# A change to a kernel

A Trainium2 kernel in raw Bass. Each change is traced through the code before it is run; then its result is given, and at the end why.

## The inputs

From the reference program:

~~~python
D_MODEL = 2048
BATCH = 1
SEQ = 256
DEPTH = 1
DEC_BATCH = 8
DEC_SEQ = 8
PAST_LEN = 2048
PAGE_SIZE = 128
N_HEADS_ATTN = 8
HEAD_DIM_QK = 64
HEAD_DIM_V = 2 * HEAD_DIM_QK
ATTN_WIDTH = N_HEADS_ATTN * HEAD_DIM_V
CONV_WIDTH = D_MODEL - ATTN_WIDTH
CONV_GROUPS = 8
CONV_KERNEL = 31
D_FF = 5632
D_PLE = 256
Q_BLOCK = 128
RMS_EPS = 1e-6
LN_EPS = 1e-5
NEG_INF = -1e30
QK_COLS = N_HEADS_ATTN * 2 * HEAD_DIM_QK
IN_COLS = 2 * QK_COLS + ATTN_WIDTH + 2 * CONV_WIDTH
POOL_NUM, POOL_DEN = 5, 4
kernel_name = "hymba_diffattn_conformer_step"
~~~

The reference program's inputs, by name, type and shape:

~~~text
x_prompt: float32 [1, 256, 2048]
x_sample: float32 [8, 8, 2048]
cache_k: float32 [1, 160, 128, 8, 128]
cache_v: float32 [1, 160, 128, 8, 128]
state_conv: float32 [1, 8, 30, 1024]
page_table: int32 [8, 16]
p_prompt: float32 [1, 1, 256, 256]
p_sample: float32 [1, 8, 8, 256]
g_ffn1: float32 [1, 2048]
w_ffn1_gate: float32 [1, 2048, 5632]
w_ffn1_up: float32 [1, 2048, 5632]
w_ffn1_down: float32 [1, 5632, 2048]
g_mix: float32 [1, 2048]
w_in: float32 [1, 2048, 5120]
lambda_q1: float32 [1, 64]
lambda_k1: float32 [1, 64]
lambda_q2: float32 [1, 64]
lambda_k2: float32 [1, 64]
g_subln: float32 [1, 128]
w_dw: float32 [1, 31, 1024]
b_dw: float32 [1, 1024]
g_conv_norm: float32 [1, 1024]
b_conv_norm: float32 [1, 1024]
w_out: float32 [1, 2048, 2048]
g_ffn2: float32 [1, 2048]
w_ffn2_gate: float32 [1, 2048, 5632]
w_ffn2_up: float32 [1, 2048, 5632]
w_ffn2_down: float32 [1, 5632, 2048]
g_ple: float32 [1, 2048]
w_ple_gate: float32 [1, 2048, 2048]
w_ple_proj: float32 [1, 256, 2048]
g_final: float32 [2048]
~~~

## The kernel

This version passes the check below. Parts that the changes do not touch are left out, as marked.

~~~python
from contextlib import ExitStack
import numpy as np
import concourse.bass as bass
from concourse import mybir
F32 = mybir.dt.float32
F32R = mybir.dt.float32r
I32 = mybir.dt.int32
ALU = mybir.AluOpType
ACT = mybir.ActivationFunctionType
AX = mybir.AxisListType
P = 128
D = 2048
SEQ = 256
NB = 8
TS = 8
NTOK = SEQ + NB * TS
KD = D // P
DFF = 5632
FPC = 4
CHUNKS = DFF // P // FPC
HEADS = 8
QD = 64
PAGE = 128
PAST = 2048
PAGES = PAST // PAGE
NPOOL = 160
TAPS = 31
HIST = TAPS - 1
TAP_STEPS = TAPS + 1
PLE_K = 2
RMS_EPS = 1e-6
LN_EPS = 1e-5
LAM_INIT = 0.2
MASKED = -1e32
SLAB = 16
RAW = 4
FFN_SLABS = 12
N_FFN = CHUNKS * FFN_SLABS
N_IN = 40
N_PRE = 8
N_WIN = N_IN - N_PRE
RING = 5
WBUF = 3
GROUPS = PAGES // 4
LAG = 2
FIRST_VALUES = GROUPS * LAG
QUARTERS = GROUPS * (NB + LAG)
POOL_TAPS = (27,) * 7 + (16,)
TAPPED = [sum(POOL_TAPS[:c]) for c in range(9)]
RESTED = [sum(TAPS - n + 1 for n in POOL_TAPS[:c]) for c in range(9)]
S_FFN1 = 0
S_IN = S_FFN1 + N_FFN
S_OUT = S_IN + N_PRE
S_FFN2 = S_OUT + KD
S_PLE = S_FFN2 + N_FFN
N_PLE = 2 + KD
SLABS_ALL = S_PLE + N_PLE
Y_PIECES = ((0, 2), (2, 5), (5, 9), (9, 13), (13, 16))
KV_SLOTS = PAGES // 2
N_KEYS = NB * TS
KCOLS = PAST + NB * TS
EV0 = 4
G_FFN1, G_MIX, G_FFN2, G_PLE, G_FINAL = (KD * i for i in range(5))
G_CN = KD * 5
B_CN = G_CN + 8
G_SUB = B_CN + 8
N_VEC = G_SUB + 1
CONV_AT = (10, 13, 16, 18, 21, 23, 26, 29)
MEAN_AT = tuple(t + 5 for t in CONV_AT)
TAPS_AT = tuple(tuple(range(max(CONV_AT[c] + 2, MEAN_AT[c - 1] if c else 0), MEAN_AT[c])) for c in range(8))
def tile_at(times, t):
    return times.index(t) if t in times else None
def taps_at(t):
    for c, quarters in enumerate(TAPS_AT):
        if t in quarters:
            n, i = len(quarters), quarters.index(t)
            first, end = TAPS * i // n, TAPS * (i + 1) // n
            cuts = [first + (end - first) * k // 5 for k in (0, 2, 3, 5)]
            return c, list(zip(cuts, cuts[1:])), i == n - 1
    return None
HEAD_AT = (11, 13, 16, 18, 21, 23, 26, 28)
def head_at(t):
    return HEAD_AT.index(t) if t in HEAD_AT else None
V_AT = {8: (0,), 9: (1,), 10: (2,), 11: (3,), 12: (4, 5), 13: (6,), 14: (7,)}
def slabs_at(t):
    if t < 8:
        return (t,)
    value, gate = tile_at(CONV_AT, t), tile_at(CONV_AT, t - 1)
    conv = (16 + 2 * value,) if value is not None else (17 + 2 * gate,) if gate is not None else ()
    return conv + tuple(8 + j for j in V_AT.get(t, ()))
PROC = [k for t in range(QUARTERS) for k in slabs_at(t)]
PROC_AT = {k: p for p, k in enumerate(PROC)}
assert sorted(PROC) == list(range(N_WIN))
def splits_at(t):
    return slabs_at(t)[1:] + slabs_at(t + 1)[:1] if t >= 8 else slabs_at(t + 1)[:1]
def ring_order():
    order = [("S", 0)]
    for t in range(QUARTERS):
        it, q = divmod(t, GROUPS)
        b = it - LAG
        if it < NB:
            order += [("K", KV_SLOTS * it + 2 * q + e) for e in range(2)]
        coming = splits_at(t)
        order += [("S", k) for k in coming[:1]]
        if t == QUARTERS - 2:
            order.append(("O", 0))
        if b >= 0:
            order += [("V", KV_SLOTS * b + 2 * q + e) for e in range(2)]
        order += [("S", k) for k in coming[1:]]
    return order
def score_order():
    order = [(b, q) for b in range(2) for q in range(GROUPS)] + [(b, "new") for b in range(2)]
    return order + [(b, g) for b in range(2, NB) for g in (*range(GROUPS), "new")]
SCORE_AT = {what: n for n, what in enumerate(score_order())}
ORDER = ring_order()
RING_AT = {what: n for n, what in enumerate(ORDER)}
OUT_SLOT = (1, 2, 3, 0)
assert RING_AT["O", 0] % RING == OUT_SLOT[0]
TURN_AT = {0: 0, 1: 1, "new": 2, 2: 3, 3: 4}
PARTS = 5
QBUF = 3
def hymba_step(nc, x_t, slabs_ffn1, slabs_in, slabs_out, slabs_ffn2, slabs_ple, k_pool, v_pool, pages,
               state_ext, p_t, vecs, dw, lams, y_t, k_t, v_tok, conv_p, conv_s):
    ctx = ExitStack()
    with ctx:
        arena_bytes = nc.sbuf_bytes_remaining - 64
        start = nc.sbuf_base
        arena_bytes -= arena_bytes % 64
        ctx.enter_context(nc.sbuf_tensor("arena", [P, arena_bytes // 4], F32))
        start = (start + 31) // 32 * 32
        at = [start]
        def place(name, shape, dt=F32, offset=None):
            size = int(np.prod(shape[1:])) * 4
            size = (size + 31) // 32 * 32
            if offset is None:
                offset = at[0]
                at[0] += size
            assert offset + size <= start + arena_bytes, (name, offset + size - start, arena_bytes)
            return nc.alloc_sbuf_tensor_at(name, shape, dt, offset=offset)
        h_at = at[0]
        h = place("h", [P, KD, NTOK])
        h_keep = nc.dram_tensor("h_keep", (P, KD, NTOK), F32, kind="Internal").ap()
        x_at = at[0]
        x_hi = place("x_hi", [P, KD, NTOK], F32R)
        x_lo = place("x_lo", [P, KD, NTOK], F32R)
        raw = [place(f"raw{i}", [P, SLAB * P]) for i in range(RAW)]
        w_at = at[0]
        w_hi = [place(f"w_hi{i}", [P, SLAB, P], F32R) for i in range(2)]
        w_lo = [place(f"w_lo{i}", [P, SLAB, P], F32R) for i in range(2)]
        mid_at = at[0]
        mid_hi = place("mid_hi", [P, FPC, NTOK], F32R)
        mid_lo = place("mid_lo", [P, FPC, NTOK], F32R)
        qk_at = at[0]
        qT = place("qT", [P, HEADS, NTOK])
        kT = place("kT", [P, HEADS, NTOK])
        v_at = at[0]
        vtok = place("vtok", [P, 3, HEADS * P])
        u_p = place("u_p", [P, 8, HIST + SEQ])
        u_s = place("u_s", [P, 8, NB, HIST + TS])
        oT = qT
        sig = [place(f"sig{i}", [P, NTOK]) for i in range(2)]
        tmp = [place(f"tmp{i}", [P, NTOK]) for i in range(2)]
        gated = place("gated", [P, NTOK])
        ssq = place("ssq", [P, NTOK])
        rms = ssq
        rinv = place("rinv", [P, NTOK])
        ident = place("ident", [P, P])
        ones = place("ones", [P, P])
        vec = place("vec", [P, N_VEC])
        wdw = place("wdw", [P, 8, TAPS + 1])
        eps = place("eps", [P, 2])
        slope_s = place("slope_s", [P, 1])
        odd_i = place("odd_i", [P, 1], I32)
        odd = place("odd", [P, 1])
        lam_row = place("lam_row", [1, 4, QD], offset=mid_at)
        lam_s = place("lam_s", [1, 8])
        neglam = place("neglam", [P, 1])
        g_sub8 = place("g_sub8", [P, 1])
        page_row = place("page_row", [1, NB * PAGES], I32)
        l_part = [place(f"l_part{i}", [P, 5]) for i in range(2)]
        l_sum = place("l_sum", [P, 1])
        l_inv = [place(f"l_inv{i}", [P, 1]) for i in range(2)]
        g_max = [place(f"g_max{i}", [P, 5]) for i in range(2)]
        g_top = place("g_top", [P, 5])
        neg_max = place("neg_max", [P, 1])
        e_bias = [place(f"e_bias{i}", [P, 5]) for i in range(2)]
        off_tab = place("off_tab", [P, 5])
        head_max = place("head_max", [P, 2, 2])
        head_sum = place("head_sum", [P, 2, 2])
        head_inv = place("head_inv", [P, 2, 2])
        head_c1 = place("head_c1", [P, 2])
        et_at = at[0]
        ET = [place(f"ET{i}", [P, 4, P]) for i in range(2)]
        ET_new = [place(f"ET_new{i}", [P, P]) for i in range(2)]
        wT_p = place("wT_p", [P, 3 * P])
        head_sq = place("head_sq", [P, SEQ])
        y_c = place("y_c", [P, NTOK])
        y_odd = place("y_odd", [P, SEQ])
        tap_s = [place(f"tap_s{i}", [P, NB, TS]) for i in range(2)]
        y_rest = place("y_rest", [P, NB, TS])
        y_s0 = place("y_s0", [P, NB, TS])
        x2_hi = place("x2_hi", [P, KD, NTOK], F32R, offset=qk_at)
        x2_lo = place("x2_lo", [P, KD, NTOK], F32R, offset=v_at)
        S = [place(f"S{i}", [P, KCOLS], offset=h_at + 4 * KCOLS * i) for i in range(2)]
        S_p = place("S_p", [P, 2, 3 * P], offset=h_at + 2 * KCOLS * 4)
        ring = raw + [place("raw4", [P, SLAB * P], offset=w_at + 3 * 4 * SLAB * P)]
        wh_at = [w_at + 4 * SLAB * P * i for i in (0, 2, 1)]
        wh_hi = [place(f"wh_hi{i}", [P, 8, P], F32R, offset=o) for i, o in enumerate(wh_at)]
        wh_lo = [place(f"wh_lo{i}", [P, 8, P], F32R, offset=o + 4 * 8 * P) for i, o in enumerate(wh_at)]
        def region(offset, end):
            cur = [offset]
            def put(name, shape, dt=F32):
                t = place(name, shape, dt, offset=cur[0])
                cur[0] += (int(np.prod(shape[1:])) * 4 + 31) // 32 * 32
                assert cur[0] <= end, name
                return t
            return put
# ... lines 218 to 243 left out
        bank = [ctx.enter_context(nc.psum_tensor(f"bank{i}", [P, 512], F32)) for i in range(8)]
        NORM = bank[7]
        K_BANK, T_BANK, E_BANK = bank[0], bank[2], bank[3]
        O_BANK = (bank[4], bank[1])
        D_BANK, G_BANK, H_BANK = bank[5], bank[6], bank[7]
        STATS = E_BANK[:, 2 * N_KEYS:2 * N_KEYS + NTOK]
        def sem(name):
            return ctx.enter_context(nc.semaphore(name))
# ... lines 252 to 314 left out
        comb_mm = sem("comb_mm")
        o_done = sem("o_done")
        h_scored = sem("h_scored")
        hs_done = sem("hs_done")
# ... lines 319 to 356 left out
        N_SMALL = 2
        def E(s):
            return s + 1 + EV0
        X_FFN1, X_IN, X_FFN2, X_PLE = (KD * i for i in range(4))
        X_OF = {0: X_FFN1, 1: X_IN, 2: X_FFN2, 3: X_PLE}
        GAINS = {0: G_FFN1, 1: G_MIX, 2: G_FFN2, 3: G_PLE}
        X_BUF = {0: (x_hi, x_lo), 1: (x_hi, x_lo), 2: (x2_hi, x2_lo), 3: (x_hi, x_lo)}
        OUT_ORDER = list(range(HEADS, KD)) + list(range(HEADS))
        S_PARTS = ((SEQ, NTOK - TS), (NTOK - TS, NTOK))
        XO = {"conv_a": 1, "heads_a": 2, "conv_b": 3, "sample_a": 4, "sample_b": 5}
        FIRST_USE = {HEADS + 4: "conv_b", 0: "sample_b"}
        def ring_full(what):
            n = RING_AT[what]
            return n % RING, 16 * (n // RING + 1)
        def window(b, head):
            flat = Qb[b % QBUF][:, :, :].rearrange("p h n -> p (h n)")
            at = 64 * (head // 2) + 16 * (head % 2)
            return flat[:, at:at + 32]
# ... lines 375 to 377 left out
            def slab(src, idx, s, slot, wait):
                if wait == "split":
                    sp.wait_ge(w_lo_done, s - RAW + 1)
                sp.dma_start(raw[slot][:, :], src[idx, :, :]).then_inc(raw_in[slot], 16)
# ... lines 382 to 398 left out
            def numbers(at):
                return [sp.value_load(page_row[0:1, 2 * at + e:2 * at + e + 1], min_val=0, max_val=NPOOL - 1)
                        for e in range(2)]
            def two_pages(pool, pages_, slot):
                for e, page in enumerate(pages_):
                    sp.dma_start(ring[slot][:, 1024 * e:1024 * e + 1024],
                                 pool[bass.ds(page, 1), :, :].rearrange("o p n -> (o p) n")
                                 ).then_inc(ring_in[slot][e], 16)
# ... lines 407 to 478 left out
                def add(n, u):
                    pool.wait_ge(sq_done, KD * norm + n + 1)
                    pool.wait_ge(ssq_done, KD * norm + n)
                    nc.gpsimd.tensor_tensor(ssq[:, :], ssq[:, :], tmp[u][:, :], ALU.add).then_inc(ssq_done, 1)
# ... lines 483 to 549 left out
                def spread(k):
                    return wdw[:, c, k:k + 1].unsqueeze(2).to_broadcast([P, NB, TS])
# ... lines 552 to 582 left out
        def _(act):
            def split_half(e):
                act.wait_ge(raw_in[0] if e else half_in, 16)
                src = raw[0][:, :].rearrange("p (k n) -> p k n", n=P)
                nc.scalar.copy(w_hi[0][:, 8 * e:8 * e + 8, :], src[:, 8 * e:8 * e + 8, :]
                               ).then_inc(w_hi_done if e else half_hi, 1)
            def split_next(base, i4, j):
                n = j + 1
                act.wait_ge(raw_in[n % 4], 16 * (base // 4 + i4 + n // 4 + 1))
                act.wait_ge(slab_done, base + 4 * i4 + j)
                nc.scalar.copy(w_hi[n % 2][:, :, :], raw[n % 4][:, :].rearrange("p (k n) -> p k n", n=P)
                               ).then_inc(w_hi_done, 1)
            def square(norm, n, buf):
                act.wait_ge(h_done, KD * norm + n + 1)
                if norm or n >= 2:
                    act.wait_ge(ssq_done, KD * norm + n - 1)
                nc.scalar.activation(tmp[buf][:, :], h[:, bass.ds(n, 1), :].rearrange("p o n -> p (o n)"),
                                     ACT.Square).then_inc(sq_done, 1)
            def root(norm):
                act.wait_ge(norm_mm, norm + 1)
                nc.scalar.activation(rms[:, :], NORM[:, 0:NTOK], ACT.Sqrt, bias=eps[:, 0:1],
                                     scale=1.0 / D).then_inc(rms_done, 1)
            def upper(norm, n):
                nc.scalar.activation(X_BUF[norm][0][:, bass.ds(n, 1), :].rearrange("p o n -> p (o n)"),
                                     h[:, bass.ds(n, 1), :].rearrange("p o n -> p (o n)"), ACT.Copy,
                                     scale=vec[:, bass.ds(GAINS[norm] + n, 1)]).then_inc(x_hi_done, 1)
            def squares(norm, d):
                for q in range(4):
                    square(norm, 4 * d + q, q % 2)
            def ffn_chunk(base, i, f_base, lag=None, norm_in=None, norm=None):
                s0 = base + FFN_SLABS * i
                def sigmoid(j):
                    if j < 8 and j % 2 == 0:
                        f = j // 2
                        act.wait_ge(gated_done, f_base + FPC * i + f + 1)
                        nc.scalar.activation(sig[f % 2][:, :], gated[:, :], ACT.Sigmoid).then_inc(sig_done, 1)
# ... lines 619 to 639 left out
            def ffn(base, f_base, norm, lag):
                ffn_chunk(base, 0, f_base, lag=lag, norm_in=norm - 1)
                with act.Fori(1, CHUNKS - 1) as i:
                    ffn_chunk(base, i, f_base)
                ffn_chunk(base, CHUNKS - 1, f_base, norm=norm)
# ... lines 645 to 662 left out
            def exp_tables():
                nc.scalar.preload_act_table_set("natural_log_exp_and_others")
            def sigmoid_tables():
                nc.scalar.preload_act_table_set("sigmoid_and_others")
            def half_up(n):
                slot, full = ring_full(("S", PROC[n // 2]))
                e = n % 2
                act.wait_ge(ring_in[slot][e], full)
                if n < WBUF:
                    act.wait_ge(slab_done, S_OUT - 1 if n < 2 else S_OUT)
                else:
                    act.wait_ge(half_mm, n - WBUF + 1)
                nc.scalar.copy(wh_hi[n % WBUF][:, :, :],
                               ring[slot][:, 1024 * e:1024 * e + 1024].rearrange("p (k n) -> p k n", n=P)
                               ).then_inc(wh_done, 1)
            def v_copy(j):
                act.wait_ge(v_turned, j + 1)
                nc.scalar.copy(vtok[:, :, P * j:P * j + P],
                               E_BANK[:, 0:3 * P].rearrange("p (a n) -> p a n", n=P)
                               ).then_inc(vtok_done, 1)
# ... lines 683 to 686 left out
                for g in groups:
                    cols = slice(512 * g, 512 * g + 512) if g < 4 else slice(PAST, KCOLS)
                    nc.scalar.activation(S[b % 2][:, cols], S[b % 2][:, cols], ACT.Exp,
                                         bias=e_bias[b % 2][:, g:g + 1],
                                         accum_out=l_part[b % 2][:, g:g + 1]).then_inc(exped, 1)
            def copy_ET(b, g):
                act.wait_ge(turned, PARTS * b + TURN_AT[g] + 1)
                if g == "new":
                    if b >= 2:
                        act.wait_ge(new_weighed, b - 1)
                    nc.scalar.copy(ET_new[b % 2][P - N_KEYS:P, :], T_BANK[P - N_KEYS:P, 0:P]).then_inc(et_done, 1)
                else:
                    if GROUPS * b + g >= 2:
                        act.wait_ge(v_used, KV_SLOTS * b + 2 * g - 2)
                    nc.scalar.copy(ET[g % 2][:, :, :], T_BANK[:, :].rearrange("p (a n) -> p a n", n=P)
                                   ).then_inc(et_done, 1)
            def out_read(b):
                act.wait_ge(v_used, KV_SLOTS * b + KV_SLOTS)
                act.wait_ge(new_weighed, b + 1)
                act.wait_ge(l_done, b + 1)
                if b:
                    act.wait_ge(comb_mm, b)
                nc.scalar.activation(O_n[:, :, :], O_BANK[b % 2][:, 0:2 * P].rearrange("p (s d) -> p s d", d=P),
                                     ACT.Copy, scale=l_inv[b % 2][:, :]).then_inc(o_read, 1)
            def head_exps(hd):
                act.wait_ge(h_maxed, 2 * hd + 2)
                for m in range(2):
                    nc.scalar.activation(S_p[:, m, 0:P], S_p[:, m, 0:P], ACT.Exp,
                                         bias=head_max[:, 0, m:m + 1], accum_out=head_sum[:, 0, m:m + 1])
                for m in range(2):
                    e = nc.scalar.activation(S_p[:, m, P:3 * P], S_p[:, m, P:3 * P], ACT.Exp,
                                             bias=head_max[:, 1, m:m + 1], accum_out=head_sum[:, 1, m:m + 1])
                e.then_inc(h_exped, 1)
            def head_copy(hd):
                act.wait_ge(h_turned, hd + 1)
                if hd:
                    act.wait_ge(h_pv, hd)
                nc.scalar.copy(wT_p[:, :], G_BANK[:, 0:3 * P]).then_inc(h_wT, 1)
            def head_out(hd):
                act.wait_ge(h_pv, hd + 1)
                if hd:
                    act.wait_ge(sub_done, hd)
                nc.scalar.activation(head_sq[:, :], H_BANK[:, 0:SEQ], ACT.Square).then_inc(sub_sqd, 1)
                nc.scalar.copy(oT[:, hd, 0:SEQ], H_BANK[:, 0:SEQ]).then_inc(h_o, 1)
            def head_root(hd):
                act.wait_ge(sub_mm, hd + 1)
                nc.scalar.activation(head_sq[:, :], G_BANK[:, 0:SEQ], ACT.Ln, bias=eps[:, 0:1],
                                     scale=1.0 / P).then_inc(sub_log, 1)
                act.wait_ge(sub_log, hd + 1)
                nc.scalar.activation(head_sq[:, :], head_sq[:, :], ACT.Exp, scale=-0.5).then_inc(sub_r, 1)
            def conv_square(c):
                act.wait_ge(ln_d, c + 1)
                nc.scalar.activation(sig[1][:, :], tmp[1][:, :], ACT.Square).then_inc(ln_sq, 1)
            def conv_root(c):
                act.wait_ge(var_mm, c + 1)
                if c:
                    act.wait_ge(ln_z, c)
                nc.scalar.activation(rms[:, :], STATS, ACT.Ln, bias=eps[:, 1:2],
                                     scale=1.0 / P).then_inc(ln_log, 1)
                act.wait_ge(ln_log, c + 1)
                nc.scalar.activation(rms[:, :], rms[:, :], ACT.Exp, scale=-0.5).then_inc(ln_r, 1)
            def conv_sigmoid(c):
                act.wait_ge(ln_z, c + 1)
                nc.scalar.activation(sig[1][:, :], tmp[1][:, :], ACT.Sigmoid, bias=vec[:, B_CN + c:B_CN + c + 1]
                                     ).then_inc(ln_sig, 1)
            def glu_sigmoid(c):
                act.wait_ge(conv_read, 2 * c + 2)
                if c:
                    act.wait_ge(u_done, c)
                nc.scalar.activation(sig[0][:, :], gated[:, :], ACT.Sigmoid).then_inc(glu_sig, 1)
            def sample_square(part):
                act.wait_ge(o_done, (NB - 1, NB)[part])
                c0, c1 = S_PARTS[part]
                nc.scalar.activation(s_norm[part][:, :, :], oT[:, :, c0:c1], ACT.Square).then_inc(s_sqd, 1)
            def sample_root(part, out):
                act.wait_ge(s_mm, part + 1)
                n = HEADS * (S_PARTS[part][1] - S_PARTS[part][0])
                flat = s_norm[part][:, :, :].rearrange("p h n -> p (h n)")
                nc.scalar.activation(flat, out[:, 0:n], ACT.Ln, bias=eps[:, 0:1], scale=1.0 / P).then_inc(s_log, 1)
                act.wait_ge(s_log, part + 1)
                nc.scalar.activation(flat, flat, ACT.Exp, scale=-0.5).then_inc(s_r, 1)
            def conv_upper(c0, c1, name):
                act.wait_ge(half_mm, 2 * N_WIN)
                act.wait_ge(ln_done, c1)
                nc.scalar.copy(x_hi[:, HEADS + c0:HEADS + c1, 0:SEQ], u_p[:, c0:c1, 0:SEQ])
                nc.scalar.copy(x_hi[:, HEADS + c0:HEADS + c1, SEQ:NTOK].rearrange("p k (s t) -> p k s t", t=TS),
                               u_s[:, c0:c1, :, 0:TS]).then_inc(xo_hi, 1)
            def heads_upper(h0, h1, name):
                act.wait_ge(half_mm, 2 * N_WIN)
                act.wait_ge(sub_done, h1)
                nc.scalar.copy(x_hi[:, h0:h1, 0:SEQ], oT[:, h0:h1, 0:SEQ]).then_inc(xo_hi, 1)
            def sample_upper(part, name):
                c0, c1 = S_PARTS[part]
                act.wait_ge(s_done, part + 1)
                nc.scalar.copy(x_hi[:, 0:HEADS, c0:c1], oT[:, :, c0:c1]).then_inc(xo_hi, 1)
            def slab_upper(j):
                act.wait_ge(raw_in[OUT_SLOT[j]], 16 * (S_OUT // 4 + 1))
                act.wait_ge(half_mm, 2 * N_WIN)
                if j:
                    act.wait_ge(v_used, KV_SLOTS * NB)
                nc.scalar.copy(w_hi[j][:, :, :], raw[OUT_SLOT[j]][:, :].rearrange("p (k n) -> p k n", n=P)
                               ).then_inc(w_hi_done, 1)
            exp_tables()
            half_up(0)
            half_up(1)
            for t in range(FIRST_VALUES):
                for k in splits_at(t):
                    half_up(2 * PROC_AT[k])
                    half_up(2 * PROC_AT[k] + 1)
            exp_scores(0, (0, 1, 4, 2, 3))
            for t in range(FIRST_VALUES, QUARTERS - GROUPS):
                it, q = divmod(t, GROUPS)
                b = it - LAG
                value, gate, glued = (tile_at(CONV_AT, t - n) for n in range(3))
                meant, scaled_c, swished = (tile_at(MEAN_AT, t - n) for n in range(3))
                begun_head, turned_head, ended_head = head_at(t), head_at(t - 1), head_at(t - 2)
                first = [2 * PROC_AT[k] + e for k in splits_at(t)[:1] for e in range(2)]
                second = [2 * PROC_AT[k] + e for k in splits_at(t)[1:] for e in range(2)]
                if q == 0 and b >= 2:
                    out_read(b - 1)
                if first:
                    half_up(first[0])
                copy_ET(b, q)
                if t - 1 in V_AT:
                    v_copy(V_AT[t - 1][-1])
                if t == FIRST_VALUES + 7:
                    out_read(0)
                if turned_head is not None:
                    head_exps(turned_head)
                if ended_head is not None:
                    head_out(ended_head)
                exp_scores(it - 1, ((0,), (1, 4), (2,), (3,))[q])
                if meant is not None:
                    conv_square(meant)
                if ended_head is not None:
                    head_root(ended_head)
                if first:
                    half_up(first[1])
                if q == 1:
                    copy_ET(b, "new")
                if turned_head is not None:
                    head_copy(turned_head)
                if gate is not None or scaled_c is not None:
                    sigmoid_tables()
                    if scaled_c is not None:
                        conv_sigmoid(scaled_c)
                    if gate is not None:
                        glu_sigmoid(gate)
                    exp_tables()
                if len(V_AT.get(t, ())) == 2:
                    v_copy(V_AT[t][0])
                if meant is not None:
                    conv_root(meant)
                for n in second:
                    half_up(n)
                if t == 32:
                    conv_upper(0, 4, "conv_a")
                if t == 33:
                    heads_upper(0, HEADS, "heads_a")
            b = NB - 1
            out_read(b - 1)
            copy_ET(b, 0)
            copy_ET(b, 1)
            copy_ET(b, "new")
            conv_upper(4, 8, "conv_b")
            copy_ET(b, 2)
            sample_square(0)
            slab_upper(0)
            copy_ET(b, 3)
            sample_root(0, G_BANK)
            sample_upper(0, "sample_a")
            out_read(b)
            sample_square(1)
            sample_root(1, H_BANK)
            sample_upper(1, "sample_b")
            slab_upper(1)
            def out_tile(i, j):
                n = 4 * i + j + 1
                if n in (2, 3):
                    act.wait_ge(raw_in[OUT_SLOT[n]], 16 * (S_OUT // 4 + 1))
                    act.wait_ge(slab_done, S_OUT + n - 1)
                    nc.scalar.copy(w_hi[n % 2][:, :, :], raw[OUT_SLOT[n]][:, :].rearrange("p (k n) -> p k n", n=P)
                                   ).then_inc(w_hi_done, 1)
                elif n > 3:
                    split_next(S_OUT, i, j)
                act.wait_ge(h_done, KD * 2 + 4 * i + j + 1)
                upper(2, 4 * i + j)
                square(2, 4 * i + j, j % 2)
            act.wait_ge(stored, 16 * 3)
            for n in range(KD):
                out_tile(n // 4, n % 4)
            act.wait_ge(p_in, 16)
            nc.scalar.copy(p_hi[:, :, :], p_raw[:, :, :]).then_inc(p_hi_done, 1)
            ffn(S_FFN2, 44, 3, 0)
            for j in range(2):
                split_next(S_PLE, 0, j)
                if j == 0:
                    squares(3, 3)
            def scaled(n):
                act.wait_ge(h_done, KD * 4 + n + 1)
                nc.scalar.activation(h_g[:, bass.ds(n, 1), :].rearrange("p o n -> p (o n)"),
                                     h[:, bass.ds(n, 1), :].rearrange("p o n -> p (o n)"), ACT.Copy,
                                     scale=vec[:, bass.ds(G_FINAL + n, 1)]).then_inc(hg_done, 1)
            def gates(i, first, last):
                s0 = S_PLE + 2 + 4 * i
                def gate(j):
                    act.wait_ge(evacuated, E(s0 + j))
                    nc.scalar.activation(sig[j % 2][:, :], gated[:, :], ACT.Sigmoid).then_inc(sig_done, 1)
                for j in range(4):
                    n = j + 3
                    if not (last and j == 3):
                        act.wait_ge(raw_in[n % 4], 16 * (S_PLE // 4 + i + n // 4 + 1))
                        act.wait_ge(slab_done, s0 + j)
                        nc.scalar.copy(w_hi[n % 2][:, :, :], raw[n % 4][:, :].rearrange("p (k n) -> p k n", n=P)
                                       ).then_inc(w_hi_done, 1)
                    if first and j == 1:
                        root(3)
                        gate(0)
                    elif not (first and j == 0):
                        square(4, 4 * i + j - 1, (j - 1) % 2)
                    if first and j == 1:
                        square(4, 0, 0)
                    if not (first and j == 0):
                        gate(j)
                        if not (last and j == 3):
                            scaled(4 * i + j - 1)
            gates(0, True, False)
            with act.Fori(1, 3) as i:
                gates(i, False, False)
            gates(3, False, True)
            exp_tables()
            square(4, KD - 1, 1)
            scaled(KD - 2)
            scaled(KD - 1)
            act.wait_ge(norm_mm, 5)
            nc.scalar.activation(rms[:, :], NORM[:, 0:NTOK], ACT.Ln, bias=eps[:, 0:1], scale=1.0 / D
                                 ).then_inc(rms_done, 1)
            act.wait_ge(rms_done, 5)
            nc.scalar.activation(rinv[:, :], rms[:, :], ACT.Exp, scale=-0.5).then_inc(r_done, 1)
        @block.vector
        def _(dve):
            vt = nc.vector
            def split_next(base, i4, j):
                n = j + 1
                dve.wait_ge(w_hi_done, base + 4 * i4 + j + 2)
                split(n)
            def split(n):
                vt.tensor_tensor(w_lo[n % 2][:, :, :], raw[n % 4][:, :].rearrange("p (k n) -> p k n", n=P),
                                 w_hi[n % 2][:, :, :].bitcast(F32), ALU.subtract).then_inc(w_lo_done, 1)
            def split_half(e):
                src = raw[0][:, :].rearrange("p (k n) -> p k n", n=P)
                dve.wait_ge(w_hi_done if e else half_hi, 1)
                vt.tensor_tensor(w_lo[0][:, 8 * e:8 * e + 8, :], src[:, 8 * e:8 * e + 8, :],
                                 w_hi[0][:, 8 * e:8 * e + 8, :].bitcast(F32), ALU.subtract
                                 ).then_inc(w_lo_done if e else half_lo, 1)
            def tile_of(t, n):
                return t[:, bass.ds(n, 1), :].rearrange("p o n -> p (o n)")
            def lower(norm, n):
                hi, lo = X_BUF[norm]
                dve.wait_ge(x_hi_done, X_OF[norm] + n + 1)
                vt.scalar_tensor_tensor(out=tile_of(lo, n), in0=tile_of(h, n),
                                        scalar=vec[:, bass.ds(GAINS[norm] + n, 1)],
                                        in1=tile_of(hi, n).bitcast(F32), op0=ALU.mult, op1=ALU.subtract
                                        ).then_inc(x_done, 1)
            def invert(norm):
                dve.wait_ge(rms_done, norm + 1)
                vt.reciprocal(rinv[:, :], rms[:, :]).then_inc(r_done, 1)
                dve.wait_ge(r_done, norm + 1)
# ... lines 955 to 1008 left out
            def ffn(base, f_base, norm, lag):
                ffn_chunk(base, 0, f_base, lag=lag, norm_in=norm - 1)
                with dve.Fori(1, CHUNKS - 1) as i:
                    ffn_chunk(base, i, f_base)
                ffn_chunk(base, CHUNKS - 1, f_base, norm=norm)
# ... lines 1014 to 1033 left out
            def query_tile(i, j):
                dve.wait_ge(slab_done, S_IN + 4 * i + j + 1)
                vt.scalar_tensor_tensor(out=tile_of(qT, 4 * i + j), in0=bank[j][:, 0:NTOK], scalar=QD ** -0.5,
                                        in1=rinv[:, :], op0=ALU.mult, op1=ALU.mult).then_inc(evacuated, 1)
# ... lines 1038 to 1110 left out
            def out_store(b):
                dve.wait_ge(comb_mm, b + 1)
                at = N_KEYS * (b % 2)
                vt.tensor_copy(oT[:, :, SEQ + TS * b:SEQ + TS * b + TS].rearrange("p (j s) q -> p s j q", s=2),
                               E_BANK[:, at:at + N_KEYS].rearrange("p (s j q) -> p s j q", s=2, q=TS)
                               ).then_inc(o_done, 1)
            def read_k(j):
                dve.wait_ge(half_mm, 2 * PROC_AT[j] + 2)
                vt.tensor_tensor(kT[:, j, :], (G_BANK if j % 2 else D_BANK)[:, 0:NTOK], rinv[:, :], ALU.mult
                                 ).then_inc(k_read, 1)
            def read_v(j):
                dve.wait_ge(half_mm, 2 * PROC_AT[8 + j] + 2)
                if j:
                    dve.wait_ge(v_turned, j)
                vt.tensor_tensor(v_buf[:, :], E_BANK[:, 0:NTOK], rinv[:, :], ALU.mult).then_inc(v_read, 1)
            def read_value(c):
                dve.wait_ge(half_mm, 2 * PROC_AT[16 + 2 * c] + 2)
                vt.tensor_tensor(tmp[0][:, :], D_BANK[:, 0:NTOK], rinv[:, :], ALU.mult).then_inc(conv_read, 1)
            def read_gate(c):
                dve.wait_ge(half_mm, 2 * PROC_AT[17 + 2 * c] + 2)
                vt.tensor_tensor(gated[:, :], D_BANK[:, 0:NTOK], rinv[:, :], ALU.mult).then_inc(conv_read, 1)
# ... lines 1132 to 1144 left out
                def w(k):
                    return wdw[:, c, k:k + 1]
                def u(k):
                    return u_p[:, c, k:k + SEQ]
# ... lines 1149 to 1160 left out
            def conv_center(c):
                dve.wait_ge(mean_mm, c + 1)
                if c:
                    dve.wait_ge(ln_done, c)
                vt.scalar_tensor_tensor(out=tmp[1][:, :], in0=STATS, scalar=-1.0 / P, in1=y_c[:, :],
                                        op0=ALU.mult, op1=ALU.add).then_inc(ln_d, 1)
            def conv_scale(c):
                dve.wait_ge(ln_r, c + 1)
                vt.scalar_tensor_tensor(out=tmp[1][:, :], in0=tmp[1][:, :], scalar=vec[:, G_CN + c:G_CN + c + 1],
                                        in1=rms[:, :], op0=ALU.mult, op1=ALU.mult).then_inc(ln_z, 1)
# ... lines 1171 to 1204 left out
            def head_scale(hd):
                dve.wait_ge(sub_r, hd + 1)
                dve.wait_ge(h_o, hd + 1)
                o = oT[:, hd, 0:SEQ]
                vt.scalar_tensor_tensor(out=o, in0=o, scalar=g_sub8[:, :], in1=head_sq[:, :],
                                        op0=ALU.mult, op1=ALU.mult).then_inc(sub_done, 1)
            def sample_scale(part):
                c0, c1 = S_PARTS[part]
                dve.wait_ge(s_r, part + 1)
                vt.scalar_tensor_tensor(out=oT[:, :, c0:c1], in0=oT[:, :, c0:c1], scalar=g_sub8[:, :],
                                        in1=s_norm[part][:, :, :], op0=ALU.mult, op1=ALU.mult).then_inc(s_done, 1)
# ... lines 1216 to 1234 left out
            def sample_added(c):
                dve.wait_ge(s_tapped, TAPPED[c + 1])
                dve.wait_ge(s_rest, RESTED[c + 1] - 1)
                ys = y_c[:, SEQ:NTOK].rearrange("p (s t) -> p s t", t=TS)
                vt.tensor_tensor(ys, y_s[c % 2][:, :, :], y_rest[:, :, :], ALU.add).then_inc(s_rest, 1)
            def heads_lower(h0, h1, name):
                dve.wait_ge(xo_hi, XO[name])
                vt.tensor_tensor(x_lo[:, h0:h1, 0:SEQ], oT[:, h0:h1, 0:SEQ],
                                 x_hi[:, h0:h1, 0:SEQ].bitcast(F32), ALU.subtract).then_inc(xo_lo, 1)
            def sample_lower(part, name):
                c0, c1 = S_PARTS[part]
                dve.wait_ge(xo_hi, XO[name])
                vt.tensor_tensor(x_lo[:, 0:HEADS, c0:c1], oT[:, :, c0:c1], x_hi[:, 0:HEADS, c0:c1].bitcast(F32),
                                 ALU.subtract).then_inc(xo_lo, 1)
            def slab_lower(j):
                dve.wait_ge(w_hi_done, S_OUT + j + 1)
                vt.tensor_tensor(w_lo[j][:, :, :], raw[OUT_SLOT[j]][:, :].rearrange("p (k n) -> p k n", n=P),
                                 w_hi[j][:, :, :].bitcast(F32), ALU.subtract).then_inc(w_lo_done, 1)
# ... lines 1253 to 1255 left out
            dve.wait_ge(h_kept, 16)
            for t in range(FIRST_VALUES):
                it, q = divmod(t, GROUPS)
                if t < 7:
                    read_scores(it, q)
# ... lines 1261 to 1270 left out
            dve.wait_ge(consts, 2)
            for t in range(FIRST_VALUES, QUARTERS - GROUPS):
                it, q = divmod(t, GROUPS)
                b = it - LAG
                value, gate, glued = (tile_at(CONV_AT, t - n) for n in range(3))
                meant, scaled_c, swished = (tile_at(MEAN_AT, t - n) for n in range(3))
                begun_head, turned_head, ended_head = head_at(t), head_at(t - 1), head_at(t - 2)
                first = [2 * PROC_AT[k] + e for k in splits_at(t)[:1] for e in range(2)]
                second = [2 * PROC_AT[k] + e for k in splits_at(t)[1:] for e in range(2)]
                new_scores = q == GROUPS - 1 and it < NB
                double = len(V_AT.get(t, ())) == 2
                tapped_c, ranges, ends = taps_at(t) or (None, (), False)
                if meant is not None:
                    sample_added(meant)
                if t - 1 in V_AT:
                    read_v(V_AT[t - 1][-1])
                if scaled_c is not None:
                    conv_scale(scaled_c)
# ... lines 1289 to 1316 left out
                if double:
                    read_v(V_AT[t][0])
                for n in second[:1]:
                    half_low(n)
# ... lines 1321 to 1415 left out
        def _(pe):
            mm = nc.tensor.matmul
            def three(out, w2, t, xh, xl, start, stop):
                mm(out, w_hi[w2][:, t, :], xh, start=start, stop=False)
                mm(out, w_hi[w2][:, t, :], xl, start=False, stop=False)
                return mm(out, w_lo[w2][:, t, :], xh, start=False, stop=stop)
# ... lines 1422 to 1431 left out
            def sum_features(norm):
                pe.wait_ge(ssq_done, KD * norm + KD)
                mm(NORM[:, 0:NTOK], ones[:, :], ssq[:, :], start=True, stop=True).then_inc(norm_mm, 1)
# ... lines 1435 to 1460 left out
            def ffn(base, f_base, norm, lag):
                ffn_chunk(base, 0, f_base, norm, lag)
                with pe.Fori(1, CHUNKS) as i:
                    ffn_chunk(base, i, f_base, norm, lag)
# ... lines 1465 to 1479 left out
            def pages_of(slot):
                return ring[slot][:, :].rearrange("p (g h k) -> p g h k", g=2, h=HEADS)
            def arrived(what):
                slot, full = ring_full(what)
                for e in range(2):
                    pe.wait_ge(ring_in[slot][e], full)
                return pages_of(slot)
# ... lines 1487 to 1495 left out
            def k_slab(j):
                if j >= 2:
                    pe.wait_ge(k_read, j - 1)
                for e in range(2):
                    half_of(2 * PROC_AT[j] + e, (G_BANK if j % 2 else D_BANK)[:, 0:NTOK])
            def v_half(j, e):
                if e == 0 and j:
                    pe.wait_ge(vtok_done, j)
                half_of(2 * PROC_AT[8 + j] + e, E_BANK[:, 0:NTOK])
            def conv_half(k, e):
                if e == 0:
                    c, gate = divmod(k - 2 * HEADS, 2)
                    if c == 0 and not gate:
                        pe.wait_ge(k_read, HEADS)
                    else:
                        pe.wait_ge(conv_read, 2 * c + gate)
                half_of(2 * PROC_AT[k] + e, D_BANK[:, 0:NTOK])
            def any_half(k, e):
                if k < 2 * HEADS:
                    v_half(k - HEADS, e)
                else:
                    conv_half(k, e)
            def v_turn(j):
                pe.wait_ge(v_read, j + 1)
                for a, t0 in enumerate((0, P, NTOK - P)):
                    e = nc.tensor.transpose(E_BANK[:, P * a:P * a + P], v_buf[:, t0:t0 + P], ident[:, :])
                e.then_inc(v_turned, 1)
            def score(b, q):
                if q == 0:
                    pe.wait_ge(qb_ready, 2 * b + 2)
                if SCORE_AT[b, q]:
                    pe.wait_ge(s_read, SCORE_AT[b, q])
                for e2 in range(2):
                    keys = arrived(("K", KV_SLOTS * b + 2 * q + e2))
                    for odd_head in range(2):
                        for j in range(4):
                            head = 2 * j + odd_head
                            e = mm(K_BANK[32 * j:32 * j + 32, 256 * e2:256 * e2 + 256], window(b, head),
                                   keys[:, :, head, :], start=odd_head == 0, stop=odd_head == 1)
                    e.then_inc(k_used, 1)
            def score_new(b):
                pe.wait_ge(s_read, SCORE_AT[b, "new"])
                pe.wait_ge(k_read, HEADS)
                for odd_head in range(2):
                    for j in range(4):
                        head = 2 * j + odd_head
                        e = mm(K_BANK[32 * j:32 * j + 32, 0:N_KEYS], window(b, head), kT[:, head, SEQ:NTOK],
                               start=odd_head == 0, stop=odd_head == 1)
                e.then_inc(new_scored, 1)
            def turn(b, g):
                n = PARTS * b + TURN_AT[g]
                pe.wait_ge(exped, n + 1)
                if n:
                    pe.wait_ge(et_done, n)
                if g == "new":
                    e = nc.tensor.transpose(T_BANK[:, 0:P], S[b % 2][:, KCOLS - P:KCOLS], ident[:, :])
                else:
                    for i in range(4):
                        at = 512 * g + P * i
                        e = nc.tensor.transpose(T_BANK[:, P * i:P * i + P], S[b % 2][:, at:at + P], ident[:, :])
                e.then_inc(turned, 1)
            def weigh(b, g):
                if g == 0 and b >= 2:
                    pe.wait_ge(o_read, b - 1)
                pe.wait_ge(et_done, PARTS * b + TURN_AT[g] + 1)
                for e2 in range(2):
                    values = arrived(("V", KV_SLOTS * b + 2 * g + e2))
                    for i in range(2):
                        first = g == 0 and e2 == 0 and i == 0
                        last = g == 3 and e2 == 1 and i == 1
                        for j in range(4):
                            e = mm(O_BANK[b % 2][32 * j:32 * j + 32, 0:2 * P], ET[g % 2][:, 2 * e2 + i, 32 * j:32 * j + 32],
                                   values[:, i, 2 * j:2 * j + 2, :], start=first, stop=last, skip_group_check=True)
                    e.then_inc(v_used, 1)
            def weigh_new(b):
                pe.wait_ge(et_done, PARTS * b + TURN_AT["new"] + 1)
                pe.wait_ge(vtok_done, HEADS)
                for j in range(4):
                    e = mm(O_BANK[b % 2][32 * j:32 * j + 32, 0:2 * P], ET_new[b % 2][P - N_KEYS:P, 32 * j:32 * j + 32],
                           vtok[P - N_KEYS:P, 2, 2 * P * j:2 * P * j + 2 * P], start=False, stop=False,
                           skip_group_check=True)
                e.then_inc(new_weighed, 1)
            def combine(b):
                pe.wait_ge(o_read, b + 1)
                pe.wait_ge(ln_log, sum(m < GROUPS * max(b + 1 + LAG, 2 * LAG) for m in MEAN_AT))
                if b == 0:
                    pe.wait_ge(cchain, 20)
                if b >= 2:
                    pe.wait_ge(o_done, b - 1)
                for odd_head in range(2):
                    at = N_KEYS * (b % 2) + 32 * odd_head
                    e = mm(E_BANK[:, at:at + 32], O_n[:, odd_head, :],
                           comb[:, odd_head, :, :].rearrange("p j q -> p (j q)"), start=True, stop=True)
                e.then_inc(comb_mm, 1)
            def head_scores(hd):
                if hd == 0:
                    pe.wait_ge(k_read, HEADS)
                    pe.wait_ge(cchain, 6)
                else:
                    pe.wait_ge(sub_log, hd)
                    pe.wait_ge(h_o, hd)
                for m, out in enumerate((G_BANK, H_BANK)):
                    rows = slice(QD * m, QD * m + QD)
                    for cols, keys_n, qs in ((0, P, 0), (P, 2 * P, P)):
                        e = mm(out[:, cols:cols + keys_n], qT[rows, hd, qs:qs + P], kT[rows, hd, 0:keys_n],
                               start=True, stop=True)
                e.then_inc(h_scored, 1)
            def head_turn(hd):
                pe.wait_ge(h_w, hd + 1)
                for i in range(3):
                    e = nc.tensor.transpose(G_BANK[:, P * i:P * i + P], S_p[:, 0, P * i:P * i + P], ident[:, :])
                e.then_inc(h_turned, 1)
            def head_values(hd):
                pe.wait_ge(h_wT, hd + 1)
                pe.wait_ge(vtok_done, hd + 1)
                v = [vtok[:, t, P * hd:P * hd + P] for t in range(2)]
                mm(H_BANK[:, 0:P], v[0], wT_p[:, 0:P], start=True, stop=True)
                mm(H_BANK[:, P:2 * P], v[0], wT_p[:, P:2 * P], start=True, stop=False)
                mm(H_BANK[:, P:2 * P], v[1], wT_p[:, 2 * P:3 * P], start=False, stop=True).then_inc(h_pv, 1)
            def head_sum(hd):
                pe.wait_ge(sub_sqd, hd + 1)
                mm(G_BANK[:, 0:SEQ], ones[:, :], head_sq[:, :], start=True, stop=True).then_inc(sub_mm, 1)
            def conv_mean(c):
                pe.wait_ge(tapped, TAP_STEPS * c + TAP_STEPS)
                pe.wait_ge(s_rest, RESTED[c + 1])
                pe.wait_ge(vtok_done, HEADS)
                if c:
                    pe.wait_ge(ln_log, c)
                    pe.wait_ge(o_done, MEAN_AT[c] // GROUPS - LAG)
                mm(STATS, ones[:, :], y_c[:, :], start=True, stop=True).then_inc(mean_mm, 1)
            def conv_var(c):
                pe.wait_ge(ln_sq, c + 1)
                mm(STATS, ones[:, :], sig[1][:, :], start=True, stop=True).then_inc(var_mm, 1)
            def sample_sum(part, out):
                pe.wait_ge(s_sqd, part + 1)
                sq = s_norm[part][:, :, :].rearrange("p h n -> p (h n)")
                mm(out[:, 0:HEADS * (S_PARTS[part][1] - S_PARTS[part][0])], ones[:, :], sq, start=True, stop=True
                   ).then_inc(s_mm, 1)
            for t in range(FIRST_VALUES):
                if t == 7:
                    k_slab(t)
                score(*divmod(t, GROUPS))
                if t < 7:
                    k_slab(t)
            score_new(0)
            score_new(1)
            for t in range(FIRST_VALUES, QUARTERS - GROUPS):
                it, q = divmod(t, GROUPS)
                b = it - LAG
                value, gate, glued = (tile_at(CONV_AT, t - n) for n in range(3))
                meant, scaled_c, swished = (tile_at(MEAN_AT, t - n) for n in range(3))
                begun_head, turned_head, ended_head = head_at(t), head_at(t - 1), head_at(t - 2)
                slabs = slabs_at(t)
                if it < NB:
                    score(it, q)
                if q == 0 and b >= 2:
                    combine(b - 1)
                turn(b, q)
                if t - 1 in V_AT:
                    v_turn(V_AT[t - 1][-1])
                if ended_head is not None:
                    head_values(ended_head)
                if slabs:
                    any_half(slabs[0], 0)
                    if ended_head is not None:
                        head_sum(ended_head)
                if meant is not None:
                    conv_mean(meant)
                if slabs:
                    any_half(slabs[0], 1)
                if q == GROUPS - 1 and it < NB:
                    score_new(it)
                if t == FIRST_VALUES + 7:
                    weigh_new(0)
                    weigh_new(1)
                weigh(b, q)
                if ended_head is not None and not slabs:
                    head_sum(ended_head)
                if begun_head is not None:
                    head_scores(begun_head)
                if turned_head is not None:
                    head_turn(turned_head)
                if q == 1:
                    turn(b, "new")
                if q == 2 and b >= 2:
                    weigh_new(b)
                if len(V_AT.get(t, ())) == 2:
                    v_turn(V_AT[t][0])
                if meant is not None:
                    conv_var(meant)
                if t == FIRST_VALUES + 7:
                    combine(0)
                if len(slabs) == 2:
                    for e in range(2):
                        any_half(slabs[1], e)
            b = NB - 1
            combine(b - 1)
            turn(b, 0)
            turn(b, 1)
            weigh(b, 0)
            turn(b, "new")
            turn(b, 2)
            weigh(b, 1)
            weigh_new(b)
            turn(b, 3)
            sample_sum(0, G_BANK)
            weigh(b, 2)
            weigh(b, 3)
            for j in range(4):
                pe.wait_ge(w_lo_done, S_OUT + j + 1)
                if j == 0:
                    pe.wait_ge(s_read, PARTS * NB)
                    pe.wait_ge(xo_lo, XO["conv_a"])
                elif j == 2:
                    pe.wait_ge(et_done, PARTS * NB)
                for n, k in enumerate(OUT_ORDER):
                    if j == 0:
                        if n == 2:
                            combine(NB - 1)
                        if k in FIRST_USE:
                            pe.wait_ge(xo_lo, XO[FIRST_USE[k]])
                        if n == 6:
                            sample_sum(1, H_BANK)
                    e = three(bank[j][:, 0:NTOK], j % 2, k, x_hi[:, k, :], x_lo[:, k, :], n == 0, n == KD - 1)
                e.then_inc(slab_done, 1)
            with pe.Fori(1, 4) as i:
                for j in range(4):
                    pe.wait_ge(evacuated, E(S_OUT + 4 * i + j - 4))
                    dense(S_OUT + 4 * i + j, j, j, order=OUT_ORDER)
            ffn(S_FFN2, 44, 2, 0)
            pe.wait_ge(p_done, 1)
            for t in range(2):
                pe.wait_ge(w_lo_done, S_PLE + t + 1)
                for q in range(8):
                    if t:
                        pe.wait_ge(proj_read, q + 1)
                    elif q % 4 == 0:
                        pe.wait_ge(evacuated, E(S_PLE - 2 + q // 4))
                    for k in range(PLE_K):
                        e = three(bank[q][:, 0:NTOK], t % 2, PLE_K * q + k, p_hi[:, k, :], p_lo[:, k, :],
                                  k == 0, k == PLE_K - 1)
                    if q < 7:
                        e.then_inc(proj_mm, 1)
                e.then_inc(slab_done, 1)
            for j in range(4):
                pe.wait_ge(proj_read, 8 + j + 1)
                dense(S_PLE + 2 + j, j, j, x_base=X_PLE if j == 0 else None)
                if j == 0:
                    pe.wait_ge(proj_read, 16)
                    sum_features(3)
            with pe.Fori(1, 4) as i:
                for j in range(4):
                    s = S_PLE + 2 + 4 * i + j
                    pe.wait_ge(evacuated, E(s - 4))
# ... lines 1750 to 1754 left out
def blocks(w, rows, cols):
    return w.reshape(rows, P, cols, P).transpose(0, 2, 1, 3)
def as_slab(b):
    return np.ascontiguousarray(np.moveaxis(b, -3, -2)).reshape(*b.shape[:-3], P, SLAB * P)
# ... lines 1759 to 1767 left out
def per_tile(v):
    return v.reshape(-1, P).T
def kernel(**inp):
# ... lines 1771 to 1774 left out
    def feature_major(prompt, sample, tiles):
        t = np.concatenate([prompt.reshape(SEQ, -1), sample.reshape(ns, -1)], 0)
        return np.ascontiguousarray(t.T.reshape(tiles, P, NTOK).transpose(1, 0, 2))
# ... lines 1778 to 1810 left out
    args = {k: nc.dram_tensor(k, v.shape, mybir.dt.from_np(v.dtype), kind="ExternalInput").ap()
            for k, v in arrays.items()}
    args |= {k: nc.dram_tensor(k, s, F32, kind="ExternalOutput").ap() for k, s in outs.items()}
# ... lines 1814 to 1825 left out
~~~

## The check

Each version is built for the chip and then run in the instruction-level simulator with its race detector on. The run must end, and the outputs must be finite and agree with the reference within bounds. A version can fail by a data race, a semaphore race, a deadlock, NaN or inf, wrong values, a read of memory that it has not written, or a refusal by the build. The simulator fills memory that was never written with NaN and refuses most reads of bytes that still belong to an earlier tile. The race detector takes semaphore waits and drains, with what follows from them, as order. Queue order serves between TensorE's matmuls and transposes, except in the row-tile case below; on another engine it does not order a compute instruction's write after an earlier compute instruction's read, whatever the distance. It also counts as data races, when nothing orders them, two engines on one PSUM bank and 32-partition quadrant, reads included; two matmuls from different row tiles of one tiling mode into one bank and quadrant; and two Pool instructions in which different Q7 cores both read or both write the same 16 partitions, the cores being counted from each operand's start partition. A wait on an engine's compute instruction covers its earlier compute instructions. Most reads of SBUF or PSUM bytes last written under another tensor's name are refused, padding included.

## Change 1, to the kernel above

~~~diff
--- before.py
+++ after.py
@@ -65,7 +65,7 @@
 B_CN = G_CN + 8
 G_SUB = B_CN + 8
 N_VEC = G_SUB + 1
-CONV_AT = (10, 13, 16, 18, 21, 23, 26, 29)
+CONV_AT = (12, 15, 17, 19, 22, 24, 26, 29)
 MEAN_AT = tuple(t + 5 for t in CONV_AT)
 TAPS_AT = tuple(tuple(range(max(CONV_AT[c] + 2, MEAN_AT[c - 1] if c else 0), MEAN_AT[c])) for c in range(8))
 def tile_at(times, t):
@@ -81,7 +81,7 @@
 HEAD_AT = (11, 13, 16, 18, 21, 23, 26, 28)
 def head_at(t):
     return HEAD_AT.index(t) if t in HEAD_AT else None
-V_AT = {8: (0,), 9: (1,), 10: (2,), 11: (3,), 12: (4, 5), 13: (6,), 14: (7,)}
+V_AT = {8: (0,), 9: (1,), 10: (2, 3), 11: (4,), 12: (5,), 13: (6,), 14: (7,)}
 def slabs_at(t):
     if t < 8:
         return (t,)
@@ -809,8 +809,6 @@
                 copy_ET(b, q)
                 if t - 1 in V_AT:
                     v_copy(V_AT[t - 1][-1])
-                if t == FIRST_VALUES + 7:
-                    out_read(0)
                 if turned_head is not None:
                     head_exps(turned_head)
                 if ended_head is not None:
@@ -820,6 +818,8 @@
                     conv_square(meant)
                 if ended_head is not None:
                     head_root(ended_head)
+                if t == FIRST_VALUES + 7:
+                    out_read(0)
                 if first:
                     half_up(first[1])
                 if q == 1:
@@ -1621,7 +1621,7 @@
                 pe.wait_ge(vtok_done, HEADS)
                 if c:
                     pe.wait_ge(ln_log, c)
-                    pe.wait_ge(o_done, MEAN_AT[c] // GROUPS - LAG)
+                pe.wait_ge(o_done, MEAN_AT[c] // GROUPS - LAG)
                 mm(STATS, ones[:, :], y_c[:, :], start=True, stop=True).then_inc(mean_mm, 1)
             def conv_var(c):
                 pe.wait_ge(ln_sq, c + 1)
~~~

### Trace

1. Hunks in order.
   - `CONV_AT` becomes (12,15,17,19,22,24,26,29), so `MEAN_AT` is (17,20,22,24,27,29,31,34). `TAPS_AT`, `PROC`, the ring order and `combine`'s `ln_log` count are derived from these.
   - `V_AT` moves the double quarter from t=12 to t=10, touching E_BANK, `v_buf` and `vtok_done`.
   - On ACT, `out_read(0)` at t=15 moves after `exp_scores`, `conv_square` and `head_root`.
   - On PE, `conv_mean` now waits on `o_done` for c=0 too.

2. Tables. `slabs_at(8..15)` gives (8), (9), (10,11), (12), (16,13), (17,14), (15), (18). Conv slabs then follow at 16 to 20, 22 to 27, 29 and 30. Every slab 0..31 appears once, so the `PROC` assertion holds. Every window slab is still queued before t=38, so the position of ("O", 0) is unchanged and the `OUT_SLOT` assertion holds. The tap quarters are 14-16, 17-19, 20-21, 22-23, 24-26, 27-28, 29-30 and 31-33. None is empty, and the older table already had two-quarter ranges.

3. Does the double quarter at t=10 lock? PE runs `v_turn(1)`, then slab 10 after `vtok_done` 2. ACT's `v_copy(1)` comes early at t=10. `read_v(2)`, `v_turn(2)` and `v_copy(2)` follow, and slab 11 waits for `vtok_done` 3. ACT's `half_up` of slab 12 needs (10,1) for its first half and (11,0) for its second. `v_copy(2)` is before both. At t=11 slab 12 waits for `vtok_done` 4. PE's `v_turn(3)` and ACT's `v_copy(V_AT[10][-1])` both precede what depends on them. At t=14, slab 15 needs `v_copy(6)`, also at t=14. No cycle here.

4. Why would `out_read(0)` move? At t=15 PE now has slab 18, so `head_sum(1)` runs between its halves and waits for `sub_sqd` 2 from ACT's `head_out(1)`. `weigh_new(0)` comes after that. With `out_read(0)` ahead of `head_out(1)` there would be a cycle. Now ACT issues `head_out(1)` and `head_root(1)` first. `head_root(1)` needs `sub_mm` 2, from `head_sum(1)` before `weigh_new`. `half_up` for slab 19 needs older halves first, then (18,0), which precedes `weigh_new`. The new place closes the loop.

5. E_BANK around t=15. For `combine(0)` the sum over m < 16 is now 0, where it was 1. No `conv_mean` precedes it, so no STATS access remains to protect against. The last V reader is `v_copy(7)`, earlier on ACT than `out_read(0)`, and `pe.wait_ge(o_read, b + 1)` covers it. `weigh_new` also waited for `vtok_done` 8.

6. Is `combine(1)` ordered after `out_store(0)`, which reads the same bank? Its own `o_done` wait starts at b=2. Any chain must start after `combine(0)` and pass through unprinted DVE lines. In the older schedule `combine(0)` already followed `ln_log` 1, so no convolution step before it could supply that chain. `conv_scale(0)` at t=16 reached ACT only after `out_read(1)`. The shift therefore removes no printed edge between these two; the site of `out_store` is left out.

7. `conv_mean` first trip: t=17, wait 17//4-2=2. `combine(0)` and `combine(1)` were issued at 15 and 16, so both reads are complete before STATS is written. Without the dedented line c=0 would have none of this protection. Later values are 3, 3, 4, 4, 5, 5, 6. `combine(2)` at t=20 waits for `ln_log` 1, `combine(3)` at 24 for 3, `combine(4)` at 28 for 5, `combine(5)` at 32 for 7. Each equals the convolutions whose mean came earlier.

8. New coincidence: a mean with q=0 and a conv slab, at t=20 (gate 3, head 3 ending) and t=24 (value 5). On PE, `combine(2)`, slab 23's first half, `head_sum(3)` and `conv_mean(1)` awaiting `o_done` 3 run before the second half. If DVE issued `read_gate(3)` before `out_store(2)`, this would lock. That order is in lines left out. The earlier t=28 mean shows only that same-quarter `o_done` was already needed, without a slab. This remains open, not a finding.

9. ACT at t=20: `conv_square(1)`, `head_root(3)`, `glu_sigmoid(3)`, `conv_root(1)`. The gate's second half needs no result of `conv_root`, and `conv_var(1)` needs only `ln_sq`. At t=27 gate 6 meets mean 4 the same way. Means two quarters apart are serialized by `dve.wait_ge(ln_done, c)` and `pe.wait_ge(ln_log, c)`. `conv_half` holds D_BANK by `conv_read` at every spacing.

10. No operand, shape or allocation changes. The riskiest new access is `conv_mean(0)` writing STATS in E_BANK after two sample combines, closed by the unconditional `o_done` wait. The remaining doubt is a deadlock at t=20 from unprinted DVE order. The forecast is a pass.

Verdict before the run: it passes the check (chance of passing: 72 in 100).

### Result

The version passed the check. It also gave the right result on a Trainium2 chip.

## Why change 1 passed

A near version deadlocked:

~~~text
DeadlockException: Deadlock detected!
simulate(): machine quiescent with 44 timeline(s) still parked — deadlock:
  core 0 I-13017: parked on SemWait { wait: SyncWait { sync_type: semaphore, id: 207, ant_name: Some("sub_sqd"), wait_mode: sem_ge_imm, wait_value: Some(2), wait_reg: None }, receive_overhead_ns: 29 }
  core 0 I-13034
~~~

From that version to this one:

~~~diff
--- before.py
+++ after.py
@@ -810,6 +810,4 @@
                 if t - 1 in V_AT:
                     v_copy(V_AT[t - 1][-1])
-                if t == FIRST_VALUES + 7:
-                    out_read(0)
                 if turned_head is not None:
                     head_exps(turned_head)
@@ -821,4 +819,6 @@
                 if ended_head is not None:
                     head_root(ended_head)
+                if t == FIRST_VALUES + 7:
+                    out_read(0)
                 if first:
                     half_up(first[1])
@@ -1622,5 +1622,5 @@
                 if c:
                     pe.wait_ge(ln_log, c)
-                    pe.wait_ge(o_done, MEAN_AT[c] // GROUPS - LAG)
+                pe.wait_ge(o_done, MEAN_AT[c] // GROUPS - LAG)
                 mm(STATS, ones[:, :], y_c[:, :], start=True, stop=True).then_inc(mean_mm, 1)
             def conv_var(c):
~~~

The easiest place to break is t=15. With `CONV_AT[1]` now 15, `slabs_at(15)` is (18), so PE issues `head_sum(1)` between slab 18's halves, ahead of `weigh_new(0)`. In the kernel before the change that quarter had no slab, and `if ended_head is not None and not slabs:` put `head_sum(1)` after `weigh_new(0)`.

`head_sum(1)` holds `pe.wait_ge(sub_sqd, hd + 1)`, value 2, raised by ACT's `head_out(1)`. In the near version `out_read(0)` stood ahead of `head_out(1)` and waited on `act.wait_ge(new_weighed, b + 1)`, value 1, which only `weigh_new(0)` raises. Each engine issues in order, so the ring closes. The message's I-13017, parked on `sub_sqd` at 2, is likely that `head_sum(1)`; the message names neither the engine nor the other half.

Here `out_read(0)` follows `head_out(1)` and `head_root(1)`, and everything it needs is issued without it. That each engine issues in order comes from the Trainium skill (the page on PSUM: ScalarE's queue is strict FIFO, and matmuls start and complete in program order); the waits come from the code.

The dedented `pe.wait_ge(o_done, MEAN_AT[c] // GROUPS - LAG)` gives `conv_mean(0)` at t=17 the value 2, so both earlier combines have been read before STATS is written in E_BANK. The near run stopped before showing what its absence does: not run.

The trace in hindsight. The forecast was right. Step 4 decided it: it rebuilt the `sub_sqd` 2 against `new_weighed` 1 cycle that the near version's message fits. Step 4's "closes the loop" has to be read as breaking it: the near version's order is the one that closes the ring. Recounted: the `o_done` waits are 2, 3, 3, 4, 4, 5, 5, 6, and the `ln_log` waits of combines 2 to 5 are 1, 3, 5, 7. Step 7's "would have none of this protection" is unproven: `conv_mean(0)` also waits on `s_rest`, which covers earlier DVE work, and the site of `out_store(1)` is left out. Steps 6 and 8 rested on left-out DVE lines; the passing run settles that `out_store(0)` and `combine(1)` are ordered, and the deadlock doubt at t=20, for this version.

To carry over. When a schedule table moves a slab into a quarter, recheck which branch places the dependent matmul (here `head_sum`) and whether another engine's wait in that quarter needs work now queued behind it.
